# A change to a kernel

A Trainium2 kernel in raw Bass. Each change is traced through the code before it is run; then its result is given, and at the end why.

## The inputs

From the reference program:

~~~python
D_MODEL = 1024
BATCH = 1
SEQ = 512
DEPTH = 2
DEC_BATCH = 8
DEC_SEQ = 1
PAST_LEN = 2048
PAGE_SIZE = 128
MIX_WIDTH = D_MODEL
HEAD_DIM = 64
NSA_WIDTH = MIX_WIDTH // 2
NSA_HEADS = NSA_WIDTH // HEAD_DIM
NSA_KV_HEADS = 2
HEADS_PER_KV = NSA_HEADS // NSA_KV_HEADS
KV_WIDTH = NSA_KV_HEADS * HEAD_DIM
N_BRANCH = 3
CMP_STRIDE = 16
CMP_BLOCK = 2 * CMP_STRIDE
CMP_HIDDEN = HEAD_DIM
SEL_BLOCK = 64
SEL_TOPN = 16
WINDOW = 512
ROPE_THETA = 500000.0
ROPE_DIM = HEAD_DIM // 4
Q_BLOCK = 64
RWKV_WIDTH = MIX_WIDTH - NSA_WIDTH
RWKV_HEAD = 64
RWKV_HEADS = RWKV_WIDTH // RWKV_HEAD
DECAY_LORA = 64
AAA_LORA = 64
GATE_LORA = 128
NSA_PROJ = NSA_WIDTH + 6 * KV_WIDTH + N_BRANCH * NSA_HEADS
RWKV_PROJ = 3 * RWKV_WIDTH + DECAY_LORA + AAA_LORA + GATE_LORA
IN_PROJ = NSA_PROJ + RWKV_PROJ
D_FF = 2816
CONV_WIDTH = 3
NORM_EPS = 1e-6
LNX_EPS = 64e-5
NEG = -1e30
FORCED_SCORE = 1e9
kernel_name = "hybrid_nsa_rwkv7_convffn_step"
~~~

The reference program's inputs, by name, type and shape:

~~~text
x_prompt: float32 [1, 512, 1024]
x_sample: float32 [8, 1, 1024]
cache_kv: float32 [2, 160, 128, 4, 2, 64]
page_table: int32 [8, 16]
state_win: float32 [2, 8, 512, 2, 2, 64]
state_wkv: float32 [2, 8, 8, 64, 64]
state_shift: float32 [2, 8, 1792]
state_conv: float32 [2, 8, 2, 2816]
norm_mix_pre: float32 [2, 1024]
norm_mix_post: float32 [2, 1024]
norm_ffn_pre: float32 [2, 1024]
norm_ffn_post: float32 [2, 1024]
w_in: float32 [2, 1024, 3096]
w_out: float32 [2, 1024, 1024]
cmp_pe: float32 [2, 2, 32, 64]
cmp_w1: float32 [2, 2, 32, 64, 64]
cmp_w2: float32 [2, 2, 64, 64]
rwkv_mu: float32 [2, 1792]
rwkv_w0: float32 [2, 512]
rwkv_w_up: float32 [2, 64, 512]
rwkv_a0: float32 [2, 512]
rwkv_a_up: float32 [2, 64, 512]
rwkv_g_up: float32 [2, 128, 512]
rwkv_k_k: float32 [2, 512]
rwkv_k_a: float32 [2, 512]
rwkv_r_k: float32 [2, 8, 64]
rwkv_lnx_w: float32 [2, 512]
rwkv_lnx_b: float32 [2, 512]
ffn_w_up: float32 [2, 1024, 5632]
ffn_conv_w: float32 [2, 3, 2816]
ffn_conv_b: float32 [2, 2816]
ffn_w_down: float32 [2, 2816, 1024]
~~~

## The kernel

This version passes the check below. Parts that the changes do not touch are left out, as marked.

~~~python
from contextlib import ExitStack
import math
import numpy as np
# ... lines 4 to 9 stand in the diff
AX = mybir.AxisListType.X
P = 128
D_MODEL, SEQ, DEPTH, DEC, PAST, PAGE = 1024, 512, 2, 8, 2048, 128
HD, HEADS, GROUPS = 64, 8, 2
PER = HEADS // GROUPS
TOK = SEQ + DEC
HALF = TOK // 2
KB = D_MODEL // P
PAGES = PAST // PAGE
N_POOL = (DEC * PAGES) + (DEC * PAGES) // 4
STRIDE, BLOCK = 16, 32
NCP = SEQ // STRIDE - 1
# ... lines 22 to 27 left out
RJ = RW // P
RP = 3 * RJ + 2
FF = 2816
FT = FF // P
NT = 10
CH = 64
SC = 128
# ... lines 35 to 38 left out
C_IN, C_GATE = 0, NT + RP
C_OUT = C_GATE + 1
C_UP = C_OUT + KB
# ... lines 42 to 48 stand in the diff
                  ("w0", RJ), ("a0", RJ), ("k_k", RJ), ("k_a", RJ), ("r_k", RJ), ("lnw", RJ),
                  ("lnb", RJ), ("cw0", FT), ("cw1", FT), ("cw2", FT), ("cb", FT)]:
    COLS[_name] = (_n, _n + _w)
    _n += _w
NCOL = _n
# ... lines 54 to 61 stand in the diff
    _n += _w
NCONST = _n
def constants():
    c = np.zeros((P, NCONST), np.float32)
    def put(name, a):
        lo, hi = CONST[name]
        c[:a.shape[0], lo:hi] = a
    p = np.arange(P)
    s64, t64 = np.arange(CH)[:, None], np.arange(CH)[None, :]
    two = lambda a: np.concatenate([a, a], 0)
    put("ident", np.eye(P))
    put("blk", (p[:, None] // HD == p[None, :] // HD).astype(np.float32))
    put("causal", np.where(p[None, :] <= p[:, None], 0.0, NEG))
    rot = np.zeros((P, P))
    half = ROPE // 2
    for g in range(GROUPS):
        for i in range(half):
            rot[g * HD + half + i, g * HD + i] = -1.0
            rot[g * HD + i, g * HD + half + i] = 1.0
    put("rot", rot)
    put("gmask", two(np.concatenate([s64 < t64, s64 <= t64], 1).astype(np.float32)))
    inv = np.float32(THETA) ** (-np.arange(half, dtype=np.float32) / np.float32(half))
    pos = np.concatenate([np.arange(SEQ), np.full(DEC, PAST)]).astype(np.float32)
    ang = (pos[None, :] * inv.astype(np.float32)[:, None]).astype(np.float32)
    cos, sin = np.ones((P, TOK), np.float32), np.zeros((P, TOK), np.float32)
    for g in range(GROUPS):
# ... lines 88 to 95 stand in the diff
           for i in range(LEVELS)]
    put("lev", two(np.concatenate(lev, 1).astype(np.float32)))
    put("lev0t", two(lev[0].T.astype(np.float32)))
    q = np.arange(SEQ).reshape(NQ, P).T
    end = np.arange(NCP) * STRIDE + BLOCK - 1
    put("cmask", np.where(end[None, None, :] <= q[:, :, None], 0.0, NEG).reshape(P, -1))
    c0, s0 = np.arange(NCS) * STRIDE, np.arange(NSEL) * SELB
    put("hit", ((c0[:, None] < s0 + SELB) & (c0[:, None] + BLOCK > s0)).astype(np.float32))
    r = np.arange(ROWS)
    put("same", (r[:, None] // PER == r[None, :] // PER).astype(np.float32))
    put("selb", (r[:, None] // HEADS == np.arange(DEC)[None, :]).astype(np.float32))
    cur = PAST // SELB
# ... lines 108 to 114 stand in the diff
    def go(self, ins):
        self.n += 1
        ins.then_inc(self.sem, 1)
    def settle(self):
        self.eng.wait_ge(self.sem, self.n)
    def do(self, ins):
        self.go(ins)
        self.settle()
    def tell(self, sem):
        self.settle()
        self.eng.sem_inc(sem, 1)
def build(nc, I, O):
# ... lines 127 to 136 stand in the diff
        gate_s = sb("gate_s", [ROWS, 3])
        state = sb("state", [P, RJ, CH])
        rstd = sb("rstd", [P, 2, HALF])
        pages = sb("pages", [1, DEC * PAGES], I32)
# ... lines 141 to 146 stand in the diff
            if reset is not None:
                where[0] = reset
            n = int(np.prod(shape))
            a = arena[:, where[0]:where[0] + n]
            where[0] += n
            assert where[0] <= ARENA, where[0]
            if len(shape) > 1:
                names = "abcde"[:len(shape)]
                a = a.rearrange(f"p ({' '.join(names)}) -> p {' '.join(names)}",
                                **{k: s for k, s in zip(names[1:], shape[1:])})
            return a
        sq = at(KB, TOK, reset=0)
        pr = at(RP, 1 + TOK, reset=0)
        prev_s = at(RP, DEC)
        lora = at(2 * RW)
        rw0 = where[0]
        dif = at(RP, SC)
        xs = at(RP, SC)
        tanw = at(SC)
        siggl = at(SC)
        sw = at(RJ, SC)
        aa = at(RJ, SC)
        gg = at(RJ, SC)
        kk = at(RJ, SC)
        t0 = at(RJ, SC)
        t1 = at(RJ, SC)
        km = at(RJ, SC)
        cum = at(RJ, SC)
        pin = at(RJ, SC)
        pex = at(RJ, SC)
# ... lines 177 to 207 left out
        pt_s = at(PAGES, ROWS)
# ... lines 209 to 228 left out
        rr = at(2, 2)
        cm = at(3, HEADS)
        pp = at(2, 2, WIN, reset=8192)
# ... lines 232 to 237 stand in the diff
        cprev = at(FT, 2, DEC)
# ... lines 239 to 250 stand in the diff
        S = {n: ctx.enter_context(nc.semaphore(n)) for n in names}
        T = {n: ctx.enter_context(nc.semaphore("loop_" + n)) for n in loop_names}
        w_ready = [ctx.enter_context(nc.semaphore(f"w_ready{i}")) for i in range(RING)]
        c_ready = [ctx.enter_context(nc.semaphore(f"c_ready{i}")) for i in range(2)]
        go = {e: ctx.enter_context(nc.semaphore(f"go_{e}")) for e in ("pe", "v", "a", "p")}
# ... lines 256 to 259 left out
        def K(name, rows=P):
            lo, hi = CONST[name]
            return cst[0:rows, lo:hi]
        def C(name, i=None):
            lo, hi = COLS[name]
            return par[:, lo:hi] if i is None else par[:, lo + i:lo + i + 1]
        ident, blk = K("ident"), K("blk")
        eye = K("eye")
        def wide(col, n):
            return col.unsqueeze(2).to_broadcast((P, col.shape[1], n))
        def bank2(b):
            return ps[:, b:b + 2, 0:HALF]
        def halves(a):
            return a.rearrange("p (h n) -> p h n", h=2)
        def b4(i, n=SC):
            return ps[:, i, 0:RJ * n].rearrange("p (j n) -> p j n", j=RJ)
        HALVES = [(h, slice(h * HALF, (h + 1) * HALF)) for h in range(2)]
# ... lines 277 to 282 stand in the diff
            eng.sem_clear(go[who])
        @block.sync
        def _(sp):
            sp.dma_start(cst[:], I["consts"]).then_inc(const_ok, 16)
            sp.dma_start(pages[:], I["pages"]).then_inc(const_ok, 16)
            sp.dma_start(x[:], I["x"].rearrange("k p t -> p k t")).then_inc(const_ok, 16)
            def host_meet(arrive, sems):
                sp.wait_ge(arrive, 4)
                for s in sems:
                    sp.sem_clear(s)
                for e in go:
                    sp.sem_inc(go[e], 1)
            with sp.Fori(0, DEPTH) as l:
                sp.dma_start(par[:], I["cols"][l]).then_inc(S["params"], 16)
                sp.dma_start(prev_s, I["shift"][l].rearrange("p (a b) -> p a b", a=RP)).then_inc(S["params"], 16)
# ... lines 298 to 304 stand in the diff
                sp.dma_start(ss, I["wkv"][l].rearrange("p (a b c) -> p a b c", a=RJ, b=DEC)).then_inc(S["loads_s"], 16)
                for n in range(C_OUT, C_OUT + RING):
                    chunk(n)
                sp.wait_ge(S["rs_out"], 1)
                sp.dma_start(O["wkv_s"][l].rearrange("p (a b c) -> p a b c", a=RJ, b=DEC), ss).then_inc(S["stores"], 16)
                sp.dma_start(O["shift"][l].rearrange("p (a b) -> p a b", a=RP), pr[:, :, SEQ:SEQ + 1 + DEC]).then_inc(S["stores"], 16)
                sp.wait_ge(S["stores"], 32)
                sp.wait_ge(S["gate_ev"], NQ + 1)
                sp.dma_start(gate_s[:], gates[0:DEC, NQ, :].rearrange("b (h n) -> b h n", n=3)).then_inc(S["gs_ready"], 16)
# ... lines 314 to 319 stand in the diff
                        r = slice(g * HD, (g + 1) * HD)
                        sp.dma_start(w1[r, c, :, r], I["w1"][l, c].rearrange("d (k e) -> d k e", k=BLOCK)).then_inc(S["w1_ready"], 16)
                        sp.dma_start(w2[r, c, r], I["w2"][l, c]).then_inc(S["w1_ready"], 16)
                        sp.dma_start(pe_c[r, c, :], I["pe"][l, c]).then_inc(S["w1_ready"], 16)
                sp.wait_ge(S["nsa_ready"], 1)
                sp.dma_start(O["kv"][l].rearrange("p (a b) -> p a b", a=6), nsa[:, 4:NT, :]).then_inc(S["stores"], 16)
# ... lines 326 to 333 stand in the diff
                    if u >= 2:
                        sp.wait_ge(S["c_free"], u - 1)
                    slot, done = cache[:, u % 2, :], c_ready[u % 2]
                    if u == 0:
                        sp.dma_start(slot[:, 0:DEC * WIN].rearrange("p (b n) -> p b n", b=DEC),
                                     I["kwin"][l].rearrange("b p n -> p b n")).then_inc(done, 16)
                        sp.dma_start(slot[:, DEC * WIN:].rearrange("p (b n) -> p b n", b=DEC),
                                     I["vwin"][l].rearrange("b p n -> p b n")).then_inc(done, 16)
                    elif u <= CMP_U:
                        dst = slot.rearrange("p (c b n t) -> p c b n t", c=2, b=2, t=PAGE)
                        for b in range(2):
                            regs = page_regs(2 * (u - 1) + b)
                            for i, r in enumerate(regs):
                                sp.dma_start(dst[:, :, b, i, :], I["kv_cmp"][l * N_POOL + r].rearrange("p (c t) -> p c t", c=2)).then_inc(done, 16)
                    else:
                        src = I["k_sel"] if u < CMP_U + 3 else I["v_sel"]
                        dst = slot.rearrange("p (b n t) -> p b n t", b=4, t=PAGE)
                        for b in range(4):
                            regs = page_regs(4 * ((u - CMP_U - 1) % 2) + b)
                            for i, r in enumerate(regs):
                                sp.dma_start(dst[:, b, i, :], src[l * N_POOL + r]).then_inc(done, 16)
                for n in range(C_OUT + RING, C_UP):
                    chunk(n)
                sp.wait_ge(S["mixed"], 1)
                sp.dma_start(cprev, I["conv"][l].rearrange("p (a b c) -> p a b c", a=FT, b=2)).then_inc(S["loads_s"], 16)
                for n in range(C_UP, N_CHUNK):
                    chunk(n)
                sp.wait_ge(S["ffn_t"], FT)
                sp.dma_start(O["conv_p"][l].rearrange("p (a b) -> p a b", a=FT), cout).then_inc(S["stores"], 16)
                sp.dma_start(O["conv_s"][l].rearrange("p (a b c) -> p a b c", a=FT, b=2), couts).then_inc(S["stores"], 16)
                sp.wait_ge(S["stores"], 16 * (6 + DEC))
                host_meet(S["arrive"], list(S.values()) + w_ready + c_ready)
            sp.dma_start(O["y"].rearrange("k p t -> p k t"), x[:]).then_inc(const_ok, 16)
            sp.wait_ge(const_ok, 64)
        @block.tensor
# ... lines 369 to 377 stand in the diff
                    pe.wait_ge(S["evac_v"], dense_n[0] - 2)
# ... lines 379 to 392 stand in the diff
                pe.wait_ge(S["norm_sq"], norm_n[0] + 1)
                for h, cols in HALVES:
                    for k in range(KB):
                        last = mmul(ps[:, 6 + h, 0:HALF], ones[:], src[:, k, cols], start=(k == 0), stop=(k == KB - 1))
                last.then_inc(S["norm_mm"], 1)
                norm_n[0] += 1
            pe.wait_ge(ones_ok, 1)
            pe.wait_ge(const_ok, 48)
# ... lines 401 to 409 stand in the diff
                    n = P if t < NQ else DEC
                    if t >= 1:
                        pe.wait_ge(S["gate_ev"], t)
                    for k in range(KB):
# ... lines 414 to 420 stand in the diff
                        c = slice(j * P, (j + 1) * P)
                        mmul(ps[:, 0, j * n:(j + 1) * n], lora[0:HD, c], tanw[0:HD, 0:n], start=True, stop=True)
# ... lines 423 to 425 left out
                pe.wait_ge(S["evac_a"], NT + RP)
                pe.wait_ge(S["evac_v"], NT + RP)
                pe.wait_ge(S["params"], 48)
# ... lines 429 to 431 left out
                mmul(ps[:, 3, 0:RJ * DEC], blk, t0[:, :, 0:DEC], start=True, stop=True).then_inc(S["rs_mm"], 1)
                pe.wait_ge(S["rs_prep"], 1)
                mmul(ps[:, 3, 0:RJ * DEC], blk, t1[:, :, 0:DEC], start=True, stop=True)
                for part in range(2):
                    for j in range(RJ):
                        for b in range(DEC):
                            for h in range(2):
                                r = slice(h * HD, (h + 1) * HD)
# ... lines 440 to 442 left out
                                else:
                                    last = mmul(ps[r, 4 + j, b * CH:(b + 1) * CH],
                                                xs[r, 2 * RJ + j, b:b + 1].to_broadcast((HD, HD)), eye[r, :], start=True, stop=True)
# ... lines 446 to 454 left out
                for i, src in ((5, kk), (6, t0)):
                    pe.wait_ge(S["rs_prep"], i)
                    mmul(ps[:, 1, 0:RJ * DEC], onesblk[:], src[:, :, 0:DEC], start=True, stop=True).then_inc(S["rs_mm"], 1)
                pe.wait_ge(S["rs_out"], 1)
                with pe.Fori(0, SEQ // SC) as _sc:
                    lora_products(SC, (T["act1"], 1), T["lora1"])
                    pe.wait_ge(T["x1"], 2)
                    mmul(ps[:, 3, :], blk, t0, start=True, stop=True).then_inc(T["kk1"], 1)
                    pe.wait_ge(T["prep"], 1)
                    mmul(ps[:, 3, :], blk, t1, start=True, stop=True).then_inc(T["kk1"], 1)
# ... lines 465 to 479 left out
                    for n, src in ((1, bt), (2, kt), (4, None)):
                        if n == 4:
                            pe.wait_ge(T["gmask"], 1)
# ... lines 483 to 505 left out
                    pe.wait_ge(T["inv_z"], LEVELS)
# ... lines 507 to 542 left out
                        last = mmul(ps[:, h, 0:HALF], K("rot"), nsa[:, tile, cols], start=True, stop=True)
# ... lines 544 to 633 left out
                mmul(ps[0:DEC, 4, 0:ROWS], K("selb", ROWS), diag[0:ROWS, 1, :], start=True, stop=True).then_inc(S["ss_mm"], 1)
# ... lines 635 to 641 left out
                for u in range(1, CMP_U + 1):
# ... lines 643 to 647 left out
                    last.then_inc(S["cmp_h"], 1)
                    pe.wait_ge(S["cmp_h"], u)
                    pe.sem_inc(S["c_free"], 1)
                    pe.wait_ge(S["cmp_act"], u)
                    if u >= 2:
                        pe.wait_ge(S["cmp_k"], u - 1)
# ... lines 654 to 656 left out
                    last.then_inc(S["cmp_o"], 1)
                pe.wait_ge(S["cmp_k"], CMP_U)
# ... lines 659 to 662 left out
                mmul(ps[0:NCS, 1, 0:ROWS], pcs[0:ROWS, 0:NCS], K("same", ROWS), start=True, stop=True).then_inc(S["ss_mm"], 1)
                pe.wait_ge(S["ss_v"], 6)
                mmul(ps[0:ROWS, 2, 0:NSEL], impt[0:NCS, :], K("hit", NCS), start=True, stop=True)
                nc.tensor.transpose(ps[0:NCS, 3, 0:ROWS], pcs[0:ROWS, 0:NCS], ident[0:ROWS, 0:ROWS]).then_inc(S["ss_mm"], 1)
# ... lines 667 to 676 left out
                for b in range(DEC):
                    last = mmul(ps[0:ROWS, 4, 0:1], qpad[:, b, :], nsa[:, 6, SEQ + b:SEQ + b + 1], start=(b == 0), stop=(b == DEC - 1))
# ... lines 679 to 681 left out
                for k in range(PAGES):
                    nc.tensor.transpose(ps[:, k // 8, (k % 8) * ROWS:(k % 8 + 1) * ROWS], flat[0:ROWS, k * P:(k + 1) * P], ident[0:ROWS, 0:ROWS])
                mmul(ps[0:DEC, 2, 0:ROWS], K("selb", ROWS), diag[0:ROWS, 0, :], start=True, stop=True).then_inc(S["ss_mm"], 1)
                pe.wait_ge(S["ss_v"], 10)
                mmul(ps[:, 7, 0:ROWS], vnew[0:DEC, 0, :], pnew[0:DEC, 0, :], stop=False, **sink)
                for half in range(2):
                    slot = unit(CMP_U + 3 + half).rearrange("p (b n t) -> p b n t", b=4, t=PAGE)
                    for b in range(4):
                        s = 4 * half + b
                        for k in range(PAGES):
                            last = mmul(ps[:, 7, s * HEADS:(s + 1) * HEADS], slot[:, b, k, :], pt_s[:, k, s * HEADS:(s + 1) * HEADS],
                                        stop=(s == DEC - 1 and k == PAGES - 1), **sink)
# ... lines 694 to 708 stand in the diff
        @block.scalar
        def _(act):
            o = Order(act, S["a_own"])
            A = nc.scalar.activation
            act.wait_ge(const_ok, 48)
            with act.Fori(0, DEPTH) as _l:
                o.n = 0
                n_dense = [0]
                def norm_root(n):
                    act.wait_ge(S["norm_v"], n)
                    o.do(A(rstd[:], rstd[:], ACT.Sqrt))
# ... lines 720 to 735 stand in the diff
                    act.wait_ge(S["gate_mm"], t + 1)
                    o.do(A(gates[0:n, t, :], ps[0:n, 6, 0:24], ACT.Sigmoid))
                    o.tell(S["gate_ev"])
                act.wait_ge(S["params"], 48)
# ... lines 740 to 744 left out
                for j in range(RJ):
                    o.go(A(sw[:, j, 0:DEC], ps[:, 0, j * DEC:(j + 1) * DEC], ACT.Sigmoid, bias=C("w0", j)))
                    o.go(A(aa[:, j, 0:DEC], ps[:, 1, j * DEC:(j + 1) * DEC], ACT.Sigmoid, bias=C("a0", j)))
                    o.go(A(gg[:, j, 0:DEC], ps[:, 2, j * DEC:(j + 1) * DEC], ACT.Copy))
# ... lines 749 to 751 left out
                o.go(A(pin[:, :, 0:DEC], sw[:, :, 0:DEC], ACT.Exp, scale=-math.exp(-0.5)))
# ... lines 753 to 757 left out
                with act.Fori(0, SEQ // SC) as _sc:
# ... lines 759 to 821 left out
                def pt_evac(u):
# ... lines 823 to 826 left out
                    o.go(A(ppt[:, u % 2, 0, 0:(t + 1) * P], ps[:, 4, 0:(t + 1) * P], ACT.Copy))
# ... lines 828 to 840 left out
                for u in range(1, CMP_U + 1):
                    act.wait_ge(S["cmp_h"], u)
                    if u >= 2:
                        act.wait_ge(S["cmp_o"], u - 1)
                    for c in range(2):
                        o.go(A(hid[:, c, :, 0:NCS], ps[:, c, 0:2 * NCS].rearrange("p (b n) -> p b n", b=2), ACT.Gelu_apprx_tanh, bias=cb[:, c:c + 1]))
                    o.tell(S["cmp_act"])
                act.wait_ge(S["ss_v"], 4)
                o.go(A(pcs[0:ROWS, 0:NCS], ps[0:ROWS, 0, 0:NCS], ACT.Exp, bias=sm[0:ROWS, 4:5], accum_out=sm[0:ROWS, 5:6]))
                o.tell(S["ss_a"])
                act.wait_ge(S["ss_v"], 8)
# ... lines 852 to 868 stand in the diff
                        act.sem_inc(S["evac_a"], 1)
                        continue
# ... lines 871 to 884 stand in the diff
                squares(sq2, hm)
                norm_root(4)
                meet(act, "a", S["arrive"])
        @block.gpsimd
        def _(pool):
            o = Order(pool, S["p_own"])
# ... lines 891 to 893 left out
            pool.sem_inc(ones_ok, 1)
            pool.wait_ge(const_ok, 48)
            with pool.Fori(0, DEPTH) as _l:
                o.n = 0
                with pool.Fori(0, SEQ // SC) as _sc:
                    q = Order(pool, T["lp"])
                    pool.wait_ge(T["gmask"], 2)
                    for lv in range(1, LEVELS):
                        lo = CONST["lev"][0] + lv * CH
                        m = cst[:, lo:lo + CH].unsqueeze(1).to_broadcast((P, RJ, CH))
# ... lines 904 to 910 left out
                for i in range(FT):
                    pool.wait_ge(S["evac_a"], NT + RP + KB + 2 * i + 1)
                    if i == 0:
                        pool.wait_ge(S["loads_s"], 32)
                    o.go(g.tensor_copy(cout[:, i, :], gx[:, i % 2, SEQ:SEQ + 2]))
                    o.go(g.tensor_copy(couts[:, i, 0, :], cprev[:, i, 1, :]))
                    o.go(g.tensor_copy(couts[:, i, 1, :], gx[:, i % 2, 2 + SEQ:2 + TOK]))
                    o.tell(S["ffn_t"])
                meet(pool, "p", S["arrive"])
        @block.vector
        def _(dve):
            o = Order(dve, S["v_own"])
            v = nc.vector
            MUL, ADD, SUB, MAX = ALU.mult, ALU.add, ALU.subtract, ALU.max
            LD = -math.exp(-0.5)
            dve.wait_ge(const_ok, 48)
            o.do(v.tensor_scalar(onesblk[:], blk, 1.0 / HD, None, MUL))
            with dve.Fori(0, DEPTH) as _l:
                dve.sem_clear(S["v_own"])
                o.n = 0
                n_dense = [0]
                def norm_inv(n):
                    dve.wait_ge(S["norm_mm"], n)
                    o.do(v.tensor_scalar(rstd[:], bank2(6), EPS, None, ADD))
                    o.do(v.reciprocal(rstd[:], rstd[:]))
                    o.tell(S["norm_v"])
                    dve.wait_ge(S["norm_a"], n)
# ... lines 938 to 954 stand in the diff
                    q.do(v.tensor_tensor(dif[:, :, 0:n], dif[:, :, 0:n], wide(C("mu"), n), MUL))
                    q.do(v.tensor_tensor(xs[:, :, 0:n], dif[:, :, 0:n], cur, ADD))
                def key_squares(q, n):
                    q.do(v.tensor_tensor(kk[:, :, 0:n], xs[:, RJ:2 * RJ, 0:n], wide(C("k_k"), n), MUL))
                    q.do(v.tensor_tensor(t0[:, :, 0:n], kk[:, :, 0:n], kk[:, :, 0:n], MUL))
                def keys(q, n, b_out):
# ... lines 961 to 963 left out
                    q.do(v.scalar_tensor_tensor(t0[:, :, 0:n], aa[:, :, 0:n], -1.0, wide(C("k_a"), n), ADD, MUL))
# ... lines 965 to 967 left out
                    q.do(v.tensor_tensor(t1[:, :, 0:n], t1[:, :, 0:n], wide(C("r_k"), n), MUL))
                def finish(q, n, rkv, dst):
                    q.do(v.tensor_tensor(kk[:, :, 0:n], kk[:, :, 0:n], t1[:, :, 0:n], MUL))
                    q.do(v.tensor_tensor(kk[:, :, 0:n], kk[:, :, 0:n], wide(C("lnw"), n), MUL))
                    q.do(v.tensor_tensor(kk[:, :, 0:n], kk[:, :, 0:n], wide(C("lnb"), n), ADD))
                    q.do(v.tensor_tensor(t0[:, :, 0:n], rkv, xs[:, 2 * RJ:3 * RJ, 0:n], MUL))
                    q.do(v.tensor_tensor(kk[:, :, 0:n], kk[:, :, 0:n], t0[:, :, 0:n], ADD))
                    q.do(v.tensor_tensor(dst, kk[:, :, 0:n], gg[:, :, 0:n], MUL))
                dve.wait_ge(S["evac_a"], NT + RP)
                dve.wait_ge(S["evac_v"], NT + RP)
                mix(o, DEC, pr[:, :, 1 + SEQ:1 + TOK], prev_s)
# ... lines 979 to 1015 left out
                with dve.Fori(0, SEQ // SC) as sc:
# ... lines 1017 to 1024 left out
                    q.do(v.tensor_tensor_scan(flat(cum), K("scan"), flat(sw), 0.0, MUL, ADD))
# ... lines 1026 to 1046 left out
                    lo = CONST["lev"][0]
                    lev0 = cst[:, lo:lo + CH].unsqueeze(1).to_broadcast((P, RJ, CH))
                    eye8 = eye.unsqueeze(1).to_broadcast((P, 2 * RJ, CH))
# ... lines 1050 to 1054 left out
                    q.do(v.tensor_tensor(w8, bank8(0), K("lev0t").unsqueeze(1).to_broadcast((P, 2 * RJ, CH)), MUL))
# ... lines 1056 to 1058 left out
                    for lv in range(1, LEVELS):
                        dve.wait_ge(T["inv_d"], lv)
                        q.go(v.tensor_tensor(z8, z8, bank8(6), ADD))
                        if lv < LEVELS - 1:
# ... lines 1063 to 1071 left out
                    q.do(v.tensor_tensor(kk, kk, b4(1), SUB))
# ... lines 1073 to 1075 left out
                    q.do(v.tensor_scalar(t1, b4(2), LNX_EPS, None, ADD))
                    q.do(v.reciprocal(t1, t1))
                    q.tell(T["var_v"])
# ... lines 1079 to 1089 stand in the diff
                def maxima(u):
                    t, n, b, s = UNITS[u][0], (UNITS[u][0] + 1) * P, 2 * (u % 2), u % 2
                    dve.wait_ge(S["sc_mm"], u + 1)
                    d = ps[:, b:b + 2, t * P:(t + 1) * P]
                    o.do(v.tensor_tensor(d, d, K("causal").unsqueeze(1).to_broadcast((P, 2, P)), ADD))
# ... lines 1095 to 1105 left out
                def pt_evac(u):
# ... lines 1107 to 1112 left out
                    if u % HEADS == HEADS - 1:
                        dve.wait_ge(S["pv"], u + 1)
                        o.go(v.tensor_copy(hm[:, 0:PER, t * P:(t + 1) * P], b4(6)))
                        o.tell(S["o_ev"])
                def compressed(t):
                    dve.wait_ge(S["at_mm"], 4 * t + 2)
                    lo = CONST["cmask"][0] + t * NCP
# ... lines 1120 to 1136 left out
                dve.wait_ge(S["gate_ev"], NQ + 1)
# ... lines 1138 to 1179 left out
                for u in range(1, CMP_U + 1):
                    dve.wait_ge(S["cmp_o"], u)
# ... lines 1182 to 1197 left out
                o.do(v.tensor_tensor(work[R, :], ps[R, 2, 0:NSEL], K("keep", ROWS), MUL))
                o.tell(S["ss_v"])
                o.do(v.tensor_tensor(work[R, :], work[R, :], K("force", ROWS), ADD))
                for _ in range(2):
# ... lines 1202 to 1214 left out
                o.do(v.tensor_scalar(diag[R, 0, :], ident[R, 0:ROWS], fs[R, PAST:PAST + 1], None, MUL))
# ... lines 1216 to 1220 left out
                dve.wait_ge(S["ss_mm"], 8)
                for g in range(GROUPS):
                    r = slice(g * HD, (g + 1) * HD)
# ... lines 1224 to 1230 stand in the diff
                        o.go(v.scalar_tensor_tensor(src[:, k, :], src[:, k, :], C(g, k), rs, MUL, MUL))
                    o.settle()
                    for k in range(KB):
                        o.go(v.tensor_tensor(x[:, k, :], x[:, k, :], src[:, k, :], ADD))
                    o.settle()
                norm_inv(2)
                add_normed(hf, "mix_post")
# ... lines 1238 to 1246 stand in the diff
                    n = NT + RP + KB + 2 * i + 1
                    dve.wait_ge(S["evac_a"], n)
                    if i >= 2:
                        dve.wait_ge(S["ffn_h"], i - 1)
                    p_, s_ = cv[:, s, 0:SEQ], cv[:, s, SEQ:TOK]
                    o.go(v.tensor_scalar(p_, gx[:, s, 0:SEQ], C("cw0", i), C("cb", i), MUL, ADD))
                    o.do(v.tensor_scalar(s_, cprev[:, i, 0, :], C("cw0", i), C("cb", i), MUL, ADD))
                    o.go(v.scalar_tensor_tensor(p_, gx[:, s, 1:1 + SEQ], C("cw1", i), p_, MUL, ADD))
                    o.do(v.scalar_tensor_tensor(s_, cprev[:, i, 1, :], C("cw1", i), s_, MUL, ADD))
# ... lines 1256 to 1272 stand in the diff
                meet(dve, "v", S["arrive"])
HEAD_ORDER = [g * PER + i for i in range(PER) for g in range(GROUPS)]
def tiles(a):
    return np.swapaxes(a.reshape(a.shape[:-1] + (-1, P)), -1, -2)
def weight_chunks(w_in, w_out, w_up, w_down):
    q_cols = np.concatenate([np.arange(h * HD, (h + 1) * HD) for h in HEAD_ORDER])
    nsa_w = HEADS * HD
    kv_w = 6 * P
    out = np.zeros((DEPTH, N_CHUNK, P, KB, P), w_in.dtype)
    def put(at, w):
        k, m = w.shape[1] // P, w.shape[2] // P
        t = w.reshape(DEPTH, k, P, m, P).transpose(0, 3, 2, 1, 4)
        for i in range(m):
            for c in range(-(-k // KB)):
                part = t[:, i, :, c * KB:(c + 1) * KB]
                out[:, at, :, 0:part.shape[2]] = part
                at += 1
        return at
# ... lines 1291 to 1293 left out
    n = put(0, np.concatenate([wq, rest, w_in[:, :, nsa_w + kv_w + 24:]], 2))
    flat = out.reshape(DEPTH, N_CHUNK, P, KB * P)
    flat[:, n, :, 0:KB * 24] = gate.reshape(DEPTH, KB, P, 24).transpose(0, 2, 1, 3).reshape(DEPTH, P, KB * 24)
    n = put(n + 1, np.concatenate([w_out[:, q_cols], w_out[:, nsa_w:]], 1))
    up = np.stack([w_up[:, :, 0:FF].reshape(DEPTH, D_MODEL, FT, P), w_up[:, :, FF:].reshape(DEPTH, D_MODEL, FT, P)], 3)
    n = put(n, up.reshape(DEPTH, D_MODEL, 2 * FF))
    n = put(n, w_down)
    assert n == N_CHUNK
    return flat
OUTS = {
    "y": (KB, P, TOK), "kv": (DEPTH, P, 6 * TOK), "win_old": (DEPTH, DEC, (WIN - 1) * 2 * P),
    "wkv_p": (DEPTH, P, RJ * CH), "wkv_s": (DEPTH, P, RJ * DEC * CH), "shift": (DEPTH, P, RP * (1 + DEC)),
    "conv_p": (DEPTH, P, FT * 2), "conv_s": (DEPTH, P, FT * 2 * DEC),
}
def kernel(x_prompt, x_sample, cache_kv, page_table, state_win, state_wkv, state_shift, state_conv,
# ... lines 1309 to 1316 left out
    cache = arr(cache_kv).reshape(DEPTH * N_POOL, PAGE, 4, P)
# ... lines 1318 to 1320 left out
    lora = np.concatenate([np.concatenate([arr(rwkv_w_up), arr(rwkv_a_up)], 1), arr(rwkv_g_up)], 2)
    wkv = arr(state_wkv).reshape(DEPTH, DEC, RJ, 2, HD, HD)
    cols = {"mix_pre": norm_mix_pre, "mix_post": norm_mix_post, "ffn_pre": norm_ffn_pre, "ffn_post": norm_ffn_post,
            "mu": rwkv_mu, "w0": rwkv_w0, "a0": rwkv_a0, "k_k": rwkv_k_k, "k_a": rwkv_k_a,
# ... lines 1325 to 1331 stand in the diff
        "shift": arr(state_shift).reshape(DEPTH, DEC, RP, P).transpose(0, 3, 2, 1).reshape(DEPTH, P, -1),
        "lora": lora,
# ... lines 1334 to 1341 left out
        "kv_cmp": fm[:, :, 0:2].reshape(DEPTH * N_POOL, P, 2 * PAGE),
        "k_sel": fm[:, :, 2],
        "v_sel": cache[:, :, 3],
        "conv": arr(state_conv).reshape(DEPTH, DEC, 2, FT, P).transpose(0, 4, 3, 2, 1).reshape(DEPTH, P, -1),
    }
    nc = bacc.Bacc("TRN2", target_bir_lowering=False, num_devices=1)
    arrays, I, O = {}, {}, {}
    for name, a in inputs.items():
        a = np.ascontiguousarray(a)
        arrays["in_" + name] = a
        I[name] = nc.dram_tensor("in_" + name, a.shape, mybir.dt.from_np(a.dtype), kind="ExternalInput").ap()
    for name, shape in OUTS.items():
        O[name] = nc.dram_tensor("out_" + name, shape, F32, kind="ExternalOutput").ap()
    build(nc, I, O)
    res = run_bass_kernel_spmd(nc, [arrays], core_ids=[0]).results[0]
    r = {n: np.asarray(res["out_" + n]) for n in OUTS}
    y = r["y"].reshape(D_MODEL, TOK).T
    kv = r["kv"].reshape(DEPTH, GROUPS, HD, 6, TOK).transpose(0, 4, 3, 1, 2)
    win_new = np.concatenate([r["win_old"].reshape(DEPTH, DEC, WIN - 1, 2, GROUPS, HD), kv[:, SEQ:, None, 4:6]], 2)
# ... lines 1361 to 1367 left out
    return tuple(np.ascontiguousarray(a) for a in outs)
~~~

## The check

Each version is built for the chip and then run in the instruction-level simulator with its race detector on. The run must end, and the outputs must be finite and agree with the reference within bounds. A version can fail by a data race, a semaphore race, a deadlock, NaN or inf, wrong values, a read of memory that it has not written, or a refusal by the build. The simulator fills memory that was never written with NaN and refuses most reads of bytes that still belong to an earlier tile.

## Change 1, to the kernel above

~~~diff
--- before.py
+++ after.py
@@ -4,6 +4,7 @@
 import concourse.bass as bass
 from concourse import mybir
 F32 = mybir.dt.float32
+F32R = mybir.dt.float32r
 I32 = mybir.dt.int32
 ALU = mybir.AluOpType
 ACT = mybir.ActivationFunctionType
@@ -42,7 +43,8 @@
 C_DOWN = C_UP + 2 * FT
 DCH = [(0, 8), (8, 16), (16, FT)]
 N_CHUNK = C_DOWN + 3 * KB
-RING = 4
+RING = 3
+RING_HI = 2
 COLS = {}
 _n = 0
 for _name, _w in [("mix_pre", KB), ("mix_post", KB), ("ffn_pre", KB), ("ffn_post", KB), ("mu", RP),
@@ -54,8 +56,7 @@
 LEVELS = 6
 CONST = {}
 _n = 0
-for _name, _w in [("ident", P), ("blk", P), ("causal", P), ("rot", P), ("gmask", P), ("cos", TOK),
-                  ("sin", TOK), ("scan", RJ * SC), ("eye", CH), ("lev", LEVELS * CH), ("lev0t", CH),
+for _name, _w in [("ident", P), ("blk", P), ("causal", P), ("rot", P), ("gmask", P), ("scan", RJ * SC), ("eye", CH), ("lev", LEVELS * CH), ("lev0t", CH),
                   ("cmask", NQ * NCP), ("hit", NSEL), ("same", ROWS), ("selb", DEC),
                   ("keep", NSEL), ("force", NSEL)]:
     CONST[_name] = (_n, _n + _w)
@@ -88,8 +89,6 @@
         for k in range(2):
             r = slice(g * HD + k * half, g * HD + (k + 1) * half)
             cos[r], sin[r] = np.cos(ang), np.sin(ang)
-    put("cos", cos)
-    put("sin", sin)
     put("scan", np.tile((np.arange(RJ * SC) % CH != 0).astype(np.float32), (P, 1)))
     put("eye", two(np.eye(CH)))
     lev = [(s64 // (2 << i) == t64 // (2 << i)) & (s64 // (1 << i) % 2 == 0) & (t64 // (1 << i) % 2 == 1)
@@ -108,7 +107,7 @@
     forced = np.isin(np.arange(NSEL), [0, cur, cur - 1]).astype(np.float32)
     put("keep", np.tile(1.0 - forced, (ROWS, 1)))
     put("force", np.tile(forced * 1e9, (ROWS, 1)))
-    return c
+    return c, np.concatenate([cos, sin], 1)
 class Order:
     def __init__(self, eng, sem):
         self.eng, self.sem, self.n = eng, sem, 0
@@ -127,10 +126,15 @@
     with ExitStack() as ctx:
         def sb(name, shape, dt=F32):
             return ctx.enter_context(nc.sbuf_tensor(name, shape, dt))
+        def at_bytes(name, base, floats, shape):
+            return nc.alloc_sbuf_tensor_at(name, shape, F32R, offset=base + 4 * floats)
         x = sb("x", [P, KB, TOK])
         hm = sb("hm", [P, KB, TOK])
         nsa = sb("nsa", [P, NT, TOK])
+        ring_base = nc.sbuf_base
         ring = sb("ring", [P, RING, KB * P])
+        ring_lo = at_bytes("ring_lo", ring_base, 0, [P, RING, KB * P])
+        ring_hi = sb("ring_hi", [P, RING_HI, KB * P], F32R)
         cst = sb("cst", [P, NCONST])
         par = sb("par", [P, NCOL])
         gates = sb("gates", [P, NQ + 1, 24])
@@ -141,6 +145,7 @@
         ones = sb("ones", [P, P])
         onesblk = sb("onesblk", [P, P])
         ARENA = 30900
+        arena_base = nc.sbuf_base
         arena = sb("arena", [P, ARENA])
         where = [0]
         def at(*shape, reset=None):
@@ -232,6 +237,7 @@
         pcp = at(HEADS, P)
         tr = at(TOK, reset=0)
         tr2 = at(TOK)
+        trig = at(2, TOK)
         hf = at(FT, TOK, reset=0)
         gx = at(2, 2 + TOK)
         cv = at(2, TOK)
@@ -239,12 +245,17 @@
         cout = at(FT, 2)
         couts = at(FT, 2, DEC)
         sq2 = at(KB, TOK)
+        HS = 20480
+        hm_hi = at_bytes("hm_hi", arena_base, HS, [P, KB, TOK])
+        hm_lo = at_bytes("hm_lo", arena_base, HS + KB * TOK, [P, KB, TOK])
+        hf_lo = at_bytes("hf_lo", arena_base, 0, [P, FT, TOK])
+        hf_hi = at_bytes("hf_hi", arena_base, 14272, [P, FT, TOK])
         ps = ctx.enter_context(nc.psum_tensor("ps", [P, 8, 512], F32))
-        names = ("arrive v_own a_own p_own params w_free dense evac_a evac_v gate_mm gate_ev norm_sq norm_mm "
+        names = ("arrive v_own a_own p_own params w_used evac_a evac_v gate_mm gate_ev norm_sq norm_mm "
                  "norm_v norm_a norm_h rs_x rs_act rs_lora rs_prep rs_mm rs_var rs_out gs_ready loads_s stores "
                  "rope_mm rope_ok nsa_ready w1_zero w1_ready vt_mm vt_ev cmpp_mm gelu_p kcp_ok at_mm pc_sub pc_exp "
                  "pc_ok pcp_ok sc_mm mx ex sc_v pt_mm pt_ev_a pt_ev_v pv o_ev qpad_ok ss_mm ss_v ss_a c_free "
-                 "cmp_h cmp_act cmp_o cmp_k mixed ffn_c ffn_act ffn_h ffn_t").split()
+                 "cmp_h cmp_act cmp_o cmp_k mixed ffn_c ffn_act ffn_h ffn_t w_hi w_lo s_hi s_lo trig_ok").split()
         loop_names = ("l_arrive lv la lp x1 act1 lora1 sig1 ld_ok kk1 root1 exp1 prep gmm gmask nmm mm_ok inv_q inv_qc "
                       "inv_d inv_z tm_mm tm_ev rh_mm rh_ev u_mm u_ev ds_mm s_ok y_ev mean_mm yc var_mm var_v "
                       "var_a").split()
@@ -277,6 +288,11 @@
         UNITS = [(t, i, g) for t in range(NQ) for i in range(PER) for g in range(GROUPS)]
         CMP_U = DEC // 2
         N_UNIT = 1 + CMP_U + 4
+        def tile_done(n):
+            if n < NT + RP:
+                return n + 1
+            down = n - (NT + RP + KB + 2 * FT)
+            return n + 2 if down < 0 else C_DOWN + 3 * (down + 1)
         def meet(eng, who, arrive):
             eng.sem_inc(arrive, 1)
             eng.wait_ge(go[who], 1)
@@ -298,7 +314,7 @@
                 sp.dma_start(lora, I["lora"][l]).then_inc(S["params"], 16)
                 def chunk(n):
                     if n >= RING:
-                        sp.wait_ge(S["w_free"], n - RING + 1)
+                        sp.wait_ge(S["w_used"], n - RING + 1)
                     sp.dma_start(ring[:, n % RING, :], I["w"][l, n]).then_inc(w_ready[n % RING], 16)
                 for n in range(C_OUT):
                     chunk(n)
@@ -314,6 +330,7 @@
                 with sp.Fori(0, SEQ // SC) as _sc:
                     host_meet(T["l_arrive"], list(T.values()))
                 sp.dma_start(O["wkv_p"][l].rearrange("p (a b) -> p a b", a=RJ), state[:]).then_inc(S["stores"], 16)
+                sp.dma_start(trig, I["trig"].rearrange("p (a t) -> p a t", a=2)).then_inc(S["trig_ok"], 16)
                 sp.wait_ge(S["w1_zero"], 1)
                 for c in range(2):
                     for g in range(GROUPS):
@@ -326,8 +343,9 @@
                 for b in range(DEC):
                     sp.dma_start(O["win_old"][l, b], I["win"][l, b]).then_inc(S["stores"], 16)
                 def page_regs(b):
-                    return [sp.value_load(pages[0:1, b * PAGES + i:b * PAGES + i + 1], min_val=0, max_val=N_POOL - 1)
-                            for i in range(PAGES)]
+                    _, pages_b = nc.values_load_multi_w_load_instructions(
+                        pages[0:1, b * PAGES:(b + 1) * PAGES], engines=[mybir.EngineType.SP], min_val=0, max_val=N_POOL - 1)
+                    return pages_b
                 for u in range(N_UNIT):
                     if u == 1:
                         sp.wait_ge(S["o_ev"], NQ)
@@ -369,9 +387,12 @@
         def _(pe):
             mmul = nc.tensor.matmul
             def w_wait(n):
-                pe.wait_ge(w_ready[n % RING], 16 * (n // RING + 1))
+                if n == C_GATE:
+                    pe.wait_ge(w_ready[n % RING], 16 * (n // RING + 1))
+                else:
+                    pe.wait_ge(S["w_lo"], n + 1 - (n > C_GATE))
             dense_n = [0]
-            def dense_tile(chunks, src):
+            def dense_tile(chunks, hi, lo, first=None):
                 b = 2 * (dense_n[0] % 3)
                 if dense_n[0] >= 3:
                     pe.wait_ge(S["evac_a"], dense_n[0] - 2)
@@ -379,14 +400,16 @@
                 for ci, (n, k0, k1) in enumerate(chunks):
                     w_wait(n)
                     for k in range(k0, k1):
+                        if first is not None:
+                            pe.wait_ge(S["s_lo"], first + k + 1)
+                        w = slice((k - k0) * P, (k - k0 + 1) * P)
+                        wh, wl = ring_hi[:, n % RING_HI, w], ring_lo[:, n % RING, w]
                         for h, cols in HALVES:
-                            last = mmul(ps[:, b + h, 0:HALF], ring[:, n % RING, (k - k0) * P:(k - k0 + 1) * P],
-                                        src[:, k, cols], start=(k == 0), stop=(ci == len(chunks) - 1 and k == k1 - 1))
-                    if ci < len(chunks) - 1:
-                        last.then_inc(S["w_free"], 1)
-                last.then_inc(S["dense"], 1)
-                pe.wait_ge(S["dense"], dense_n[0] + 1)
-                pe.sem_inc(S["w_free"], 1)
+                            out = ps[:, b + h, 0:HALF]
+                            mmul(out, wh, hi[:, k, cols], start=(k == 0), stop=False)
+                            mmul(out, wh, lo[:, k, cols], start=False, stop=False)
+                            last = mmul(out, wl, hi[:, k, cols], start=False, stop=(ci == len(chunks) - 1 and k == k1 - 1))
+                    last.then_inc(S["w_used"], 1)
                 dense_n[0] += 1
             norm_n = [0]
             def norm(src):
@@ -401,9 +424,8 @@
             with pe.Fori(0, DEPTH) as _l:
                 dense_n[0] = norm_n[0] = 0
                 norm(sq)
-                pe.wait_ge(S["norm_h"], 1)
                 for m in range(NT + RP):
-                    dense_tile([(m, 0, KB)], hm)
+                    dense_tile([(m, 0, KB)], hm_hi, hm_lo, 0 if m == 0 else None)
                 w_wait(C_GATE)
                 wg = ring[:, C_GATE % RING, 0:KB * 24].rearrange("p (k n) -> p k n", k=KB)
                 for t in range(NQ + 1):
@@ -414,7 +436,7 @@
                         last = mmul(ps[0:n, 6, 0:24], hm[:, k, t * P:t * P + n], wg[:, k, :], start=(k == 0), stop=(k == KB - 1))
                     last.then_inc(S["gate_mm"], 1)
                 pe.wait_ge(S["gate_mm"], NQ + 1)
-                pe.sem_inc(S["w_free"], 1)
+                pe.sem_inc(S["w_used"], 1)
                 def lora_products(n, ready, done):
                     pe.wait_ge(*ready)
                     for j in range(RJ):
@@ -694,15 +716,13 @@
                 last.then_inc(S["ss_mm"], 1)
                 pe.wait_ge(S["mixed"], 1)
                 for m in range(KB):
-                    dense_tile([(C_OUT + m, 0, KB)], hm)
+                    dense_tile([(C_OUT + m, 0, KB)], hm_hi, hm_lo, KB if m == 0 else None)
                 norm(sq2)
                 norm(sq2)
-                pe.wait_ge(S["norm_h"], 3)
                 for m in range(2 * FT):
-                    dense_tile([(C_UP + m, 0, KB)], hm)
-                pe.wait_ge(S["ffn_h"], FT)
+                    dense_tile([(C_UP + m, 0, KB)], hm_hi, hm_lo, 2 * KB if m == 0 else None)
                 for m in range(KB):
-                    dense_tile([(C_DOWN + 3 * m + i, a, b) for i, (a, b) in enumerate(DCH)], hf)
+                    dense_tile([(C_DOWN + 3 * m + i, a, b) for i, (a, b) in enumerate(DCH)], hf_hi, hf_lo, 3 * KB if m == 0 else None)
                 norm(sq2)
                 pe.wait_ge(S["norm_mm"], 4)
                 meet(pe, "pe", S["arrive"])
@@ -720,16 +740,31 @@
                     o.tell(S["norm_a"])
                 def evac(dst):
                     n = n_dense[0]
-                    act.wait_ge(S["dense"], n + 1)
+                    act.wait_ge(S["w_used"], tile_done(n))
                     A(dst, ps[:, 2 * (n % 3), 0:HALF], ACT.Copy).then_inc(S["evac_a"], 1)
                     n_dense[0] += 1
+                def split_w(*chunks):
+                    for n in chunks:
+                        if n != C_GATE and n < N_CHUNK:
+                            act.wait_ge(w_ready[n % RING], 16 * (n // RING + 1))
+                            if n >= RING_HI:
+                                act.wait_ge(S["w_used"], n - RING_HI + 1)
+                            A(ring_hi[:, n % RING_HI, :], ring[:, n % RING, :], ACT.Copy).then_inc(S["w_hi"], 1)
+                def split_s(dst, src, k):
+                    A(dst[:, k, :], src[:, k, :], ACT.Copy).then_inc(S["s_hi"], 1)
                 def squares(dst, src):
                     for k in range(KB):
                         o.go(A(dst[:, k, :], src[:, k, :], ACT.Square))
                     o.tell(S["norm_sq"])
                 squares(sq, x)
+                split_w(0, 1)
                 norm_root(1)
+                for k in range(KB):
+                    act.wait_ge(S["norm_h"], k + 1)
+                    split_s(hm_hi, hm, k)
                 for m in range(NT + RP):
+                    if m + 2 < C_GATE:
+                        split_w(m + 2)
                     evac(nsa[:, m, 0:HALF] if m < NT else pr[:, m - NT, 1:1 + HALF])
                 for t in range(NQ + 1):
                     n = P if t < NQ else DEC
@@ -852,17 +887,25 @@
                 flat = ssel.rearrange("p a b -> p (a b)")
                 o.go(A(flat[0:ROWS, 0:PAST + 1], flat[0:ROWS, 0:PAST + 1], ACT.Exp, bias=sm[0:ROWS, 8:9], accum_out=sm[0:ROWS, 9:10]))
                 o.tell(S["ss_a"])
+                split_w(C_OUT, C_OUT + 1)
                 act.wait_ge(S["mixed"], 1)
+                for k in range(KB):
+                    split_s(hm_hi, hm, k)
                 for m in range(KB):
+                    split_w(C_OUT + m + 2)
                     evac(hf[:, m, 0:HALF])
                 act.wait_ge(S["evac_a"], NT + RP + KB)
                 act.wait_ge(S["evac_v"], NT + RP + KB)
                 squares(sq2, hf)
                 norm_root(2)
-                act.wait_ge(S["norm_h"], 2)
+                act.wait_ge(S["norm_h"], KB + 1)
                 squares(sq2, x)
                 norm_root(3)
+                for k in range(KB):
+                    act.wait_ge(S["norm_h"], KB + 1 + k + 1)
+                    split_s(hm_hi, hm, k)
                 for m in range(2 * FT):
+                    split_w(C_UP + m + 2)
                     i, n = m // 2, n_dense[0]
                     n_dense[0] += 1
                     if m % 2:
@@ -871,14 +914,19 @@
                     if i >= 2:
                         act.wait_ge(S["ffn_c"], i - 1)
                         act.wait_ge(S["ffn_t"], i - 1)
-                    act.wait_ge(S["dense"], n + 1)
+                    act.wait_ge(S["w_used"], tile_done(n))
                     for h in range(2):
                         o.go(A(gx[:, i % 2, 2 + h * HALF:2 + (h + 1) * HALF], ps[:, 2 * (n % 3) + h, 0:HALF], ACT.Copy))
                     o.tell(S["evac_a"])
                     act.wait_ge(S["ffn_c"], i + 1)
                     o.go(A(cv[:, i % 2, :], cv[:, i % 2, :], ACT.Gelu_apprx_tanh))
                     o.tell(S["ffn_act"])
+                act.wait_ge(S["w_used"], C_DOWN)
+                for k in range(FT):
+                    act.wait_ge(S["ffn_h"], k + 1)
+                    split_s(hf_hi, hf, k)
                 for m in range(KB):
+                    split_w(*(C_DOWN + 3 * m + i for i in (2, 3, 4)))
                     evac(hm[:, m, 0:HALF])
                 act.wait_ge(S["evac_a"], NT + RP + 2 * KB + 2 * FT)
                 act.wait_ge(S["evac_v"], NT + RP + 2 * KB + 2 * FT)
@@ -938,17 +986,33 @@
                 rs = rstd[:].rearrange("p h n -> p (h n)")
                 def evac(dst):
                     n = n_dense[0]
-                    dve.wait_ge(S["dense"], n + 1)
+                    dve.wait_ge(S["w_used"], tile_done(n))
                     v.tensor_copy(dst, ps[:, 2 * (n % 3) + 1, 0:HALF]).then_inc(S["evac_v"], 1)
                     n_dense[0] += 1
+                n_split = [0, 0]
+                def split_w(*chunks):
+                    for n in chunks:
+                        if n != C_GATE and n < N_CHUNK:
+                            n_split[0] += 1
+                            dve.wait_ge(S["w_hi"], n_split[0])
+                            r = ring[:, n % RING, :]
+                            v.tensor_tensor(ring_lo[:, n % RING, :], r, ring_hi[:, n % RING_HI, :], SUB).then_inc(S["w_lo"], 1)
+                def split_s(dst, src, hi, blocks):
+                    for k in range(blocks):
+                        n_split[1] += 1
+                        dve.wait_ge(S["s_hi"], n_split[1])
+                        v.tensor_tensor(dst[:, k, :], src[:, k, :], hi[:, k, :], SUB).then_inc(S["s_lo"], 1)
                 dve.wait_ge(S["params"], 48)
+                split_w(0, 1)
                 norm_inv(1)
                 for k in range(KB):
-                    o.go(v.scalar_tensor_tensor(hm[:, k, :], x[:, k, :], C("mix_pre", k), rs, MUL, MUL))
-                o.tell(S["norm_h"])
+                    v.scalar_tensor_tensor(hm[:, k, :], x[:, k, :], C("mix_pre", k), rs, MUL, MUL).then_inc(S["norm_h"], 1)
+                split_s(hm_lo, hm, hm_hi, KB)
                 o.go(v.memset(pr[:, :, 0:1], 0.0))
                 o.go(v.memset(state[:], 0.0))
                 for m in range(NT + RP):
+                    if m + 2 < C_GATE:
+                        split_w(m + 2)
                     evac(nsa[:, m, HALF:TOK] if m < NT else pr[:, m - NT, 1 + HALF:1 + TOK])
                 def mix(q, n, cur, prev):
                     q.do(v.tensor_tensor(dif[:, :, 0:n], prev, cur, SUB))
@@ -1079,11 +1143,12 @@
                     dve.wait_ge(T["var_a"], 1)
                     finish(q, SC, rk, hm[:, RJ:2 * RJ, bass.ds(sc * SC, SC)])
                     meet(dve, "v", T["l_arrive"])
+                dve.wait_ge(S["trig_ok"], 16)
                 for n, tile in enumerate((0, 1, 2, 3, 4, 6, 8)):
                     scale = HD ** -0.5 if tile < 4 else 1.0
-                    o.go(v.scalar_tensor_tensor(tr, nsa[:, tile, :], scale, K("cos"), MUL, MUL))
+                    o.go(v.scalar_tensor_tensor(tr, nsa[:, tile, :], scale, trig[:, 0, :], MUL, MUL))
                     dve.wait_ge(S["rope_mm"], n + 1)
-                    o.do(v.scalar_tensor_tensor(halves(tr2), bank2(0), scale, halves(K("sin")), MUL, MUL))
+                    o.do(v.scalar_tensor_tensor(halves(tr2), bank2(0), scale, halves(trig[:, 1, :]), MUL, MUL))
                     o.do(v.tensor_tensor(nsa[:, tile, :], tr, tr2, ADD))
                     o.tell(S["rope_ok"])
                 o.tell(S["nsa_ready"])
@@ -1224,7 +1289,10 @@
                     src = ps[r, 7, 0:ROWS].rearrange("p (b h) -> p h b", h=HEADS)[:, g * PER:(g + 1) * PER, :]
                     o.go(v.tensor_copy(hm[r, 0:PER, SEQ:TOK], src))
                 o.tell(S["mixed"])
+                split_w(C_OUT, C_OUT + 1)
+                split_s(hm_lo, hm, hm_hi, KB)
                 for m in range(KB):
+                    split_w(C_OUT + m + 2)
                     evac(hf[:, m, HALF:TOK])
                 def add_normed(src, g):
                     for k in range(KB):
@@ -1238,9 +1306,9 @@
                 o.tell(S["norm_h"])
                 norm_inv(3)
                 for k in range(KB):
-                    o.go(v.scalar_tensor_tensor(hm[:, k, :], x[:, k, :], C("ffn_pre", k), rs, MUL, MUL))
+                    v.scalar_tensor_tensor(hm[:, k, :], x[:, k, :], C("ffn_pre", k), rs, MUL, MUL).then_inc(S["norm_h"], 1)
+                split_s(hm_lo, hm, hm_hi, KB)
                 o.go(v.memset(gx[:, :, 0:2], 0.0))
-                o.tell(S["norm_h"])
                 dve.wait_ge(S["loads_s"], 32)
                 def conv(i):
                     s = i % 2
@@ -1256,17 +1324,21 @@
                     o.go(v.scalar_tensor_tensor(cv[:, s, :], gx[:, s, 2:2 + TOK], C("cw2", i), cv[:, s, :], MUL, ADD))
                     o.tell(S["ffn_c"])
                 for i in range(FT):
+                    split_w(C_UP + 2 * i + 2)
                     dve.sem_inc(S["evac_v"], 1)
                     conv(i)
                     n_dense[0] += 1
                     n = n_dense[0]
-                    dve.wait_ge(S["dense"], n + 1)
+                    split_w(C_UP + 2 * i + 3)
+                    dve.wait_ge(S["w_used"], tile_done(n))
                     dve.wait_ge(S["ffn_act"], i + 1)
                     o.do(v.tensor_tensor(halves(hf[:, i, :]), halves(cv[:, i % 2, :]), bank2(2 * (n % 3)), MUL))
                     dve.sem_inc(S["evac_v"], 1)
                     dve.sem_inc(S["ffn_h"], 1)
                     n_dense[0] += 1
+                split_s(hf_lo, hf, hf_hi, FT)
                 for m in range(KB):
+                    split_w(*(C_DOWN + 3 * m + i for i in (2, 3, 4)))
                     evac(hm[:, m, HALF:TOK])
                 norm_inv(4)
                 add_normed(hm, "ffn_post")
@@ -1325,7 +1397,8 @@
             "r_k": arr(rwkv_r_k).reshape(DEPTH, RW), "lnw": rwkv_lnx_w, "lnb": rwkv_lnx_b,
             "cw0": conv_w[:, 0], "cw1": conv_w[:, 1], "cw2": conv_w[:, 2], "cb": ffn_conv_b}
     inputs = {
-        "consts": constants(),
+        "consts": constants()[0],
+        "trig": constants()[1],
         "pages": arr(page_table).reshape(1, -1),
         "x": np.concatenate([xp, xs], 0).T.reshape(KB, P, TOK),
         "cols": np.concatenate([tiles(arr(cols[n])) for n in COLS], 2),
~~~

### Trace

1. Hunks in order.
- `F32R` alias; `RING` 4 to 3; new `RING_HI = 2`.
- `cos` and `sin` leave `CONST`; `constants()` returns a pair, the second part going to input `trig`.
- New aliases: `ring_lo` over `ring`; `hm_hi`, `hm_lo`, `hf_lo`, `hf_hi` over the arena. New buffer `ring_hi`; new view `trig`.
- Semaphores: `w_free` and `dense` go; `w_used`, `w_hi`, `w_lo`, `s_hi`, `s_lo`, `trig_ok` come.
- SP: `chunk` waits on `w_used`; `trig` is loaded per layer; page registers come from one multi-load.
- PE: three F32R matmuls per block; waits on `w_lo` and `s_lo`; waits on `norm_h` and `ffn_h` go.
- ACT and DVE: `split_w`, `split_s`; evacuations wait on `w_used`.
- DVE: `norm_h` is raised per block; the `tell` after the `gx` memset goes; rope reads `trig`.

2. Space. `ring` loses 4096 bytes, `cst` loses 1040 floats (4160 bytes), `ring_hi` adds 8192. The net is -64 bytes per partition. It fits if the aliases do not advance the allocator; that builder behaviour is not printed.

3. Chunk counts. RJ=4, RP=14, so C_GATE=24, C_OUT=25, C_UP=33, C_DOWN=77, N_CHUNK=101. Each chunk raises `w_used` once, the gate through `pe.sem_inc(S["w_used"], 1)` after its `gate_mm` wait. SP loading chunk 3 waits for 1, so chunk 0 has been consumed. ACT writing `ring_hi` for chunk 25 waits for 24: chunk 23, the previous holder of slot 1, is done. PE waits `w_lo >= n + 1 - (n > C_GATE)`: chunk 25 needs 25, and 24 earlier splits plus its own make 25. `tile_done(24)` = 26, chunk 25 used; `tile_done(76)` = 80, chunks 77 to 79 used. These agree.

4. Can the splits deadlock? At m=0 ACT splits chunk 2, needing `w_used` 1, tile 0; chunks 0 and 1 were split before. At m=21 it splits 23; m=22 and 23 skip. The out loop splits 27 to 34, so C_UP and C_UP+1 are ready. The up loop at m=43 splits chunk 78, needing `w_used` 77, all up tiles; tile 43 needs only evacuations through tile 40. In the down loop, m=0 splits 79, 80, 81, needing 78, 79, 80, each reached by tile 0; m=7 splits only 100. DVE follows the same order. No cycle.

5. Does in-place `ring_lo` race with DMA or ACT? ACT reads after `w_ready`, DVE writes after `w_hi`, PE reads after `w_lo`, and SP overwrites after `w_used`. Every reader lies on one chain. MATMULs finish in program order according to the Trainium skill's TensorE page, so one increment on the last matmul covers the group.

6. Arena overlaps, in floats. `hm_hi` is 20480..24640 and `hm_lo` 24640..28800. `hf` is 0..11440, `gx` to 12484, `cv` to 13524, `cprev` to 13876, `cout` to 13920, `couts` to 14272, `sq2` to 18432. `hf_hi` is 14272..25712, over `sq2`, `hm_hi` and part of `hm_lo`. ACT fills it only after `act.wait_ge(S["w_used"], C_DOWN)`, when all up matmuls, and hence both earlier norms, are done. The final `squares(sq2, hm)` waits for the last evacuations, after PE's `hf_hi` reads. At the first phase, `mix` waits for both evacuation counts before arena scratch is written. These overlaps are ordered.

7. `trig` occupies 1040..2080, over `pr`. Its DMA follows the SP loop's final `host_meet`, and the shift store was waited for by `S["stores"], 32`. DVE waits `trig_ok`. Some neighbouring arena views are left out, so other users of that range cannot be read off here.

8. `s_lo` bases 0, KB, 2*KB, 3*KB match three groups of 8 and one of 22. `hm` blocks raise `norm_h`, ACT copies and raises `s_hi`, DVE then reads `hm` after waiting `s_hi`. That chain also covers DVE's own write-then-read of `hm`. The out norm's `tell` makes `norm_h` 9, and ACT's waits KB+1 and KB+2 onward fit.

9. Operands: the F32R tiles are written by ACT and DVE, both able to write SBUF, and a 260-column output fits a bank. `start` is set once per bank at k=0. Legal as far as printed.

10. Removed waits: the block `o.go(v.memset(gx[:, :, 0:2], 0.0))` was followed by `o.tell(S["norm_h"])`, whose `settle` waited on `v_own`. That line is gone. Who now waits for the memset before `gx` columns 0 and 1 are read? Following DVE: `wait_ge(loads_s, 32)` is a DMA semaphore; `split_w(C_UP + 2)` waits `w_hi` and writes `ring_lo`; a `sem_inc`; then `conv(0)` waits `evac_a` 33 and issues `o.go(v.tensor_scalar(p_, gx[:, s, 0:SEQ], ...))`, reading columns 0 and 1. The first `settle` comes with the following `o.do`, after this read has issued.

11. Could `w_hi` or `evac_a` carry the memset transitively? `w_hi` for chunk 35 needs `w_used` for chunk 33, which needs `w_lo` of chunk 33 and `s_lo` 24, all raised by DVE before the memset. `evac_a` 33 comes from ACT after the same tile. Nobody waits for a DVE increment at or after the memset before this read. So no semaphore orders it.

12. Does the engine's own order suffice? The Trainium skill's VectorE page says the DRAIN does not make a same-engine read-after-write safe without a wait; it also reports that one intervening DVE op removed the stale read, and `split_w` is such an op. That concerns silicon values, not a race detector that tracks semaphores. The rest of this kernel settles dependent DVE pairs, for example `add_normed` between its two loops. The `pr` memset differs: the first `mix` call reads columns from 1+SEQ and its `do` settles the memset.

13. Weighing: slots, counts, aliases and deadlock candidates close. The single open access is the memset of `gx[:, :, 0:2]` against the first `conv` read, unordered on every schedule since the wait was removed. The forecast is a data race reported there; the remaining doubt is whether the detector accepts in-order DVE execution with an op in between.

Verdict before the run: it fails with a data race (chance of passing: 32 in 100).

### Result

The version failed with a data race.

~~~text
RaceCondition: Single-core race (core 0)
READ(arena) without proper synchronization with prior op WRITE(arena) which is DVE instruction #726, but this READ is only synchronized with DVE instructions through #725.
Prior Instruction I-17384 : DVE Memset out=[dt.float32@arena_set+11440:[[30900, 128], [522, 2], [1, 2]]] mode=Const constant=0  update:S[v_own]++1
Current Instruction I-17390 : DVE TensorScalarPtr wait:S[evac_a]>=33 out=[dt.float32@arena_set+12484:[[30900, 128], [1, 512]]] in=[dt.float32@arena_set+11440:[[30900, 128], [1, 512]], dt.float32@par_set+74:[[162, 128], [1, 1]], dt.float32@par_set+140:[[162, 128], [1, 1]]] op0=AluOpType.mult reverse0=False op1=AluOpType.add reverse1=False apply_transpose=False is_tensor_scalar_addr=False is_scalar_tensor_tensor=False is_tensor_tensor_scan=False negate_second_output=False  update:S[v_own]++1
~~~

## Trying a fix

Step 10 found it: the Memset at arena+11440 is DVE #726, and conv(0)'s TensorScalarPtr, waiting only for evac_a>=33, is synchronized through #725. The repair can supply a v_own wait between them; `o.do` at the memset restores exactly that.

~~~diff
--- before.py
+++ after.py
@@ -1309,5 +1309,5 @@
                     v.scalar_tensor_tensor(hm[:, k, :], x[:, k, :], C("ffn_pre", k), rs, MUL, MUL).then_inc(S["norm_h"], 1)
                 split_s(hm_lo, hm, hm_hi, KB)
-                o.go(v.memset(gx[:, :, 0:2], 0.0))
+                o.do(v.memset(gx[:, :, 0:2], 0.0))
                 dve.wait_ge(S["loads_s"], 32)
                 def conv(i):
~~~

With `o.do`, DVE waits until v_own covers the memset before `loads_s`, `split_w` and `conv(0)`, so both gx slots are ordered before their first reads. The memset needs nothing from another engine, so no cycle arises, and no count changes. The remaining risk is a fault the early stop hid: the up loop, the `hf_hi` and `hf_lo` splits, the three-chunk down tiles, layer two, or the F32R accuracy. The printed counts there close. Chance of passing: 83 in 100.

The patched version passed the check.

The run confirms that one `v_own` wait at the `gx` memset is enough for the whole change to pass the simulator check; it was not run on a chip. The patch cures the fault for the check and keeps every part of the change. It gives up only DVE's freedom to go on to its next instructions before the memset ends.

## Why change 1 failed

The rule that decides the case, shown by the message, is that DVE program order does not count as synchronization. A DVE read of DVE's own earlier write needs a wait that covers the write, or an explicit drain. In the starting kernel the `settle` inside `o.tell(S["norm_h"])` gave that wait after the memset.

For a chip, the Trainium skill's VectorE page says that the DRAIN does not make a same-engine read-after-write safe, but reports that one intervening DVE op removed the measured stale reads. The `split_w` subtraction stands between; not run.

On a chip. Only the checker objects to this; by the code and the pages no harm to the result on a chip follows (not run).

The trace in hindsight. The forecast before the change was run was right. Steps 10 and 11 decided it: they asked what the removed `tell` had settled, then whether another wait carries the memset's increment.

Steps 12 and 13 left open whether the detector accepts in-order DVE execution with an op in between; the result settles that it does not. Step 2 rested on a guess that the aliases do not advance the allocator, and step 7 on left-out arena views; the patched version shows that neither stops the simulator check. The trace named no second fault, and the run of the patched version showed none.

To carry over. When a change removes a signalling helper such as `tell`, check which same-engine write its built-in wait had settled, and whether any remaining wait covers that write before the engine reads those bytes.
